# A change to a kernel

A Trainium2 kernel in raw Bass. Each change is traced through the code before it is run; then its result is given, and at the end why.

## The inputs

From the reference program:

~~~python
D_MODEL = 1024
BATCH = 1
SEQ = 256
DEPTH = 2
DEC_BATCH = 8
DEC_SEQ = 1
PAST_LEN = 2048
PAGE_SIZE = 128
LRU_WIDTH = D_MODEL
LRU_HEADS = 16
LRU_BLOCK = LRU_WIDTH // LRU_HEADS
CONV_A_WIDTH = 4
LRU_C = 8.0
SC_WIDTH = D_MODEL
CONV_B_WIDTH = 3
PLE_DIM = 256
D_FF = 3 * D_MODEL
N_EXPERTS = 8
TOP_K = 2
D_FF_EXPERT = 3 * D_MODEL // 2
N_DENSE = (DEPTH + 1) // 2
N_MOE = DEPTH // 2
EPS = 1e-6
IN_COLS = 2 * LRU_WIDTH + 3 * SC_WIDTH + 2 * D_MODEL
SPLIT_IDX = (LRU_WIDTH, 2 * LRU_WIDTH, 2 * LRU_WIDTH + SC_WIDTH,
             2 * LRU_WIDTH + 2 * SC_WIDTH, 2 * LRU_WIDTH + 3 * SC_WIDTH,
             2 * LRU_WIDTH + 3 * SC_WIDTH + D_MODEL)
kernel_name = "hawk_shortconv_parallel_hybrid_step"
~~~

The reference program's inputs, by name, type and shape:

~~~text
x_prompt: float32 [1, 256, 1024]
x_sample: float32 [8, 1, 1024]
state_lru_h: float32 [2, 8, 1024]
state_conv_a: float32 [2, 8, 3, 1024]
state_conv_b: float32 [2, 8, 2, 1024]
p_prompt: float32 [2, 1, 256, 256]
p_sample: float32 [2, 8, 1, 256]
norm_mix: float32 [2, 1024]
w_in: float32 [2, 1024, 7168]
conv_a_w: float32 [2, 4, 1024]
conv_a_b: float32 [2, 1024]
lru_wx: float32 [2, 16, 64, 64]
lru_bx: float32 [2, 1024]
lru_wa: float32 [2, 16, 64, 64]
lru_ba: float32 [2, 1024]
lru_lambda: float32 [2, 1024]
w_a_out: float32 [2, 1024, 1024]
conv_b_w: float32 [2, 3, 1024]
w_b_out: float32 [2, 1024, 1024]
w_o: float32 [2, 1024, 1024]
norm_ffn: float32 [2, 1024]
ffn_w_gu: float32 [1, 1024, 6144]
ffn_w_dn: float32 [1, 3072, 1024]
router: float32 [1, 1024, 8]
moe_w_gu: float32 [1, 8, 1024, 3072]
moe_w_dn: float32 [1, 8, 1536, 1024]
norm_ple: float32 [2, 1024]
w_ple_gate: float32 [2, 1024, 1024]
w_ple_proj: float32 [2, 256, 1024]
final_norm: float32 [1024]
~~~

## The kernel

This version passes the check below. Parts that the changes do not touch are left out, as marked.

~~~python
import math
from contextlib import ExitStack
import concourse.bass as bass
from concourse import mybir
F32 = mybir.dt.float32
F16 = mybir.dt.float16
ALU = mybir.AluOpType
ACT = mybir.ActivationFunctionType
AX = mybir.AxisListType
P = 128
SEQ, NSAMP, D, LAYERS = 256, 8, 1024, 2
T = SEQ + NSAMP
C = D // P
HEADS, HB = 16, 64
PLE, PC = 256, 2
FF, FE, NE = 3072, 1536, 8
EPS = 1e-6
WS, XS = 256.0, 16.0
UNSCALE = 1.0 / (WS * XS)
SLOTS = 4
# ... lines 21 to 27 stand in the diff
N_MIX = [0, MIX_U + (FFN_IT + 3) * SEC + SEC]
N_GU = N_MIX[0] + MIX_U
# ... lines 30 to 35 stand in the diff
A_EXT = 3 + T + 24
B_EXT = 2 + T + 16
def row_table():
    at, out = 0, {}
    for name, n in (("norm_mix", 2), ("conv_a_w", 8), ("conv_a_b", 2), ("lru_bx", 2), ("lru_ba", 2),
                    ("lru_lambda", 2), ("conv_b_w", 6), ("norm_ffn", 2), ("norm_ple", 2), ("final_norm", 1),
                    ("state_lru_h", 16), ("state_conv_a", 48), ("state_conv_b", 32)):
        out[name] = (at, n)
        at += n
# ... lines 45 to 51 stand in the diff
        def sb(name, shape, dt=F32):
            return ctx.enter_context(nc.sbuf_tensor(name, shape, dt))
        def sem(name):
            return ctx.enter_context(nc.semaphore(name))
        raw = sb("raw", [P, SLOTS, UNIT])
        wh = sb("wh", [P, SLOTS, UNIT], F16)
        wl = sb("wl", [P, SLOTS, UNIT], F16)
        h = sb("h", [P, C, T])
        xa = sb("xa", [P, C, A_EXT])
        ub = sb("ub", [P, C, B_EXT])
        ya = sb("ya", [P, C, T])
# ... lines 63 to 66 left out
        xn = sb("xn", [P, 2, C, T], F16)
        ga = sb("ga", [P, 2, C, T], F16)
        gb = sb("gb", [P, 2, C, T], F16)
# ... lines 70 to 72 left out
        ot = sb("ot", [P, 2, 2, T])
        var = sb("var", [P, T])
        std = sb("std", [P, T])
        rstd = sb("rstd", [P, T])
        rtmp = sb("rtmp", [P, T])
        ident = sb("ident", [P, P])
        ones = sb("ones", [P, P])
# ... lines 80 to 89 left out
        smq = sb("smq", [P, C, NSAMP])
        st = sb("st", [P, C, 30])
# ... lines 92 to 97 stand in the diff
        top = sb("top", [P, 3])
        den = sb("den", [P, 3])
        pr = sb("pr", [P, 3, NE])
# ... lines 101 to 105 left out
        hid = w1[:].rearrange("p a c t -> p (a c t)").bitcast(F16).rearrange("p (s c t) -> p s c t", s=2, c=24)
        w1_flat = w1[:].rearrange("p a c t -> p (a c t)")
        vrows = w1_flat[:, 0:D]
# ... lines 109 to 116 stand in the diff
        pair_u, pair_w = pair2[:, 0], pair2[:, 1]
        plew = side[:].rearrange("p a c n -> p (a c n)").rearrange("p (k n) -> p k n", k=PC)
        acc = ctx.enter_context(nc.psum_tensor("acc", [P, 4, 512], F32))
        aux = ctx.enter_context(nc.psum_tensor("aux", [P, 4, 512], F32))
        w_loaded = [sem(f"w_loaded{i}") for i in range(SLOTS)]
        hi_done, lo_done = sem("hi_done"), sem("lo_done")
        unit_mm = sem("unit_mm")
        evac_done = sem("evac_done")
        aux_full, aux_done = sem("aux_full"), sem("aux_done")
        ot_free, pair_free = sem("ot_free"), sem("pair_free")
        dv = sem("dv")
        vec_step, act_step = sem("vec_step"), sem("act_step")
        const_ready = sem("const_ready")
        small_loaded, x_loaded, p_loaded = sem("small_loaded"), sem("x_loaded"), sem("p_loaded")
        side_loaded = sem("side_loaded")
        sq_ready = sem("sq_ready")
        nf_ready, nh_ready, xn_ready = sem("nf_ready"), sem("nh_ready"), sem("xn_ready")
        ua_ready = sem("ua_ready")
# ... lines 135 to 144 stand in the diff
        AX_NORM, AX_GATES, AX_STATES, AX_PLE = [], [], [], []
        at = AX_P
        for l in range(LAYERS):
# ... lines 148 to 150 left out
            AX_NORM.append(AX_STATES[-1] + 1)
# ... lines 152 to 158 stand in the diff
        AX_NORM.append(at + 1)
# ... lines 160 to 162 left out
        def _(sp):
# ... lines 164 to 166 left out
            def load(n, src, slot, k, it=None, step=0):
                cols = src.shape[-1]
                if it is not None:
                    sp.wait_ge(hi_done, it * step + (n - LEAD))
                    sp.wait_ge(lo_done, it * step + (n - LEAD))
                elif n >= SLOTS:
                    sp.wait_ge(hi_done, n - LEAD)
                    sp.wait_ge(lo_done, n - LEAD)
                dst = raw[:, slot, 0:k * cols].rearrange("p (c m) -> p c m", c=k)
                sp.dma_start(dst, src).then_inc(w_loaded[slot], 16)
# ... lines 177 to 209 left out
            dn = a["moe_w_dn"][0].rearrange("e (c p) m -> p e c m", p=P)
            with sp.Fori(0, NE) as e:
                for u in range(MOE_GU):
                    col = (u % 2) * FE + (u // 2) * 256
# ... lines 214 to 221 stand in the diff
            sp.dma_start(o["y_prompt"][0, P:2 * P, :], yrows[:, 1, :]).then_inc(y_out, 16)
            sp.dma_start(o["y_sample"][:, 0, :], yrows[0:NSAMP, 2, :]).then_inc(y_out, 16)
            sp.wait_ge(y_out, 48)
        @block.gpsimd
        def _(pool):
            nc.gpsimd.memset(side[:], 0.0).then_inc(const_ready, 1)
            nc.gpsimd.memset(ident[:], 0.0).then_inc(const_ready, 1)
            nc.gpsimd.memset(ones[:], 1.0).then_inc(const_ready, 1)
            nc.gpsimd.memset(eps[:], EPS).then_inc(const_ready, 1)
            nc.gpsimd.memset(tiny[:], 1e-30).then_inc(const_ready, 1)
            nc.gpsimd.memset(xa[:, :, 0:3], 0.0).then_inc(const_ready, 1)
# ... lines 233 to 243 stand in the diff
                    for k in range(2):
                        at = k * HB
                        pool.dma_start(side[at:at + HB, g, :, at:at + HB], heads[k]).then_inc(side_loaded, 16)
# ... lines 247 to 250 left out
            for l in range(LAYERS):
# ... lines 252 to 254 left out
                for dst, r, n in ((o["conv_a_prompt"][l, 0], 0, 3), (o["conv_a_sample"][l, :, 2, :], 3, NSAMP),
                                  (o["conv_b_prompt"][l, 0], 11, 2), (o["conv_b_sample"][l, :, 1, :], 13, NSAMP),
                                  (o["lru_h_prompt"][l], 21, 1), (o["lru_h_sample"][l], 22, NSAMP)):
                    pool.dma_start(dst, rows[r:r + n, :]).then_inc(rows_out, 16)
# ... lines 259 to 266 stand in the diff
        def _(pe):
            ax = [0]
            def aux_bank():
                i = ax[0]
                ax[0] += 1
                if i >= 4:
                    pe.wait_ge(aux_done, i - 3)
                return aux[:, i % 4, :]
            def unit(n, slot, half, x, k_chunks, cols, x0=0, at=None, it=None, step=0):
                extra = 0 if it is None else it * step
                if it is not None:
                    pe.wait_ge(evac_done, extra + (n - 1))
                    pe.wait_ge(hi_done, extra + (n + 1))
# ... lines 280 to 286 stand in the diff
                tl = wl[:, slot, 0:k_chunks * cols].rearrange("p (c m) -> p c m", c=k_chunks)
                for m in range(cols // P):
                    bank = acc[:, 2 * half + m, 0:T]
# ... lines 290 to 306 left out
            def norm_stats():
                k = norms[0]
                norms[0] += 1
                bank = aux_bank()
                for c in range(C):
                    if c % 2 == 0:
# ... lines 313 to 319 stand in the diff
                for c in range(4):
                    last = nc.tensor.transpose(bank[:, c * P:c * P + N_ROWS], vrows[0:N_ROWS, (4 * g + c) * P:(4 * g + c + 1) * P],
                                               ident[0:N_ROWS, 0:N_ROWS])
                last.then_inc(aux_full, 1)
# ... lines 324 to 375 left out
            ple(0, N_PLE[0])
            mixer(1)
# ... lines 378 to 403 stand in the diff
            for t, (lo, n) in enumerate(((0, P), (P, P), (SEQ, NSAMP))):
                for g in range(2):
                    bank = aux_bank()
# ... lines 407 to 410 left out
        def _(act):
# ... lines 412 to 429 left out
            def aux_bank():
                i = ax[0]
                ax[0] += 1
                act.wait_ge(aux_full, i + 1)
                return aux[:, i % 4, :]
            def hi(n, size=UNIT, it=None, step=0, slot=None):
                s = n % SLOTS if slot is None else slot
                extra = 0 if it is None else it * step
                turn = 16 * (n // SLOTS + 1)
                act.wait_ge(w_loaded[s], turn if it is None else it * (16 * step // SLOTS) + turn)
                if n >= SLOTS:
                    act.wait_ge(unit_mm, (n - LEAD) if it is None else extra + (n - LEAD))
                nc.scalar.activation(wh[:, s, 0:size], raw[:, s, 0:size], ACT.Copy, scale=WS).then_inc(hi_done, 1)
            def psum_ready(n, it=None, step=0):
                act.wait_ge(unit_mm, n + 1 if it is None else it * step + (n + 1))
                return acc[:, 2 * (n % 2):2 * (n % 2) + 2, 0:T]
# ... lines 446 to 462 left out
            def evac(n, dst, func=ACT.Copy, scale=UNSCALE):
                nc.scalar.activation(dst, psum_ready(n), func, scale=scale).then_inc(evac_done, 1)
            def evac_ot(n):
                if ots[0] >= 2:
# ... lines 467 to 473 stand in the diff
                nc.scalar.activation(vec[:, 4 * g:4 * g + 4, 0:N_ROWS],
                                     aux_bank().rearrange("p (c r) -> p c r", c=4)[:, :, 0:N_ROWS],
                                     ACT.Copy).then_inc(aux_done, 1)
# ... lines 477 to 552 left out
            def gate_up(n, u, p, it, step, pairs):
                src = psum_ready(n, it, step)
                s = p % 2
                if u % 2 == 0:
                    act.wait_ge(pair_free, it * pairs + (prs[0] + p + 1))
                    nc.scalar.activation(pair_g[:, s], src, ACT.Copy, scale=UNSCALE)
                    nc.scalar.activation(pair_t[:, s], src, ACT.Tanh, scale=0.5 * UNSCALE).then_inc(evac_done, 1)
                else:
                    nc.scalar.activation(pair_u[:, s], src, ACT.Copy, scale=UNSCALE).then_inc(evac_done, 1)
# ... lines 562 to 573 left out
                    evac_ot(n)
            ple(0, N_PLE[0])
# ... lines 576 to 601 stand in the diff
                for g in range(2):
                    nc.scalar.activation(yrows[0:n, t, g * 512:(g + 1) * 512], aux_bank()[0:n, :],
                                         ACT.Copy).then_inc(aux_done, 1)
        @block.vector
        def _(vec_e):
# ... lines 607 to 610 left out
            def op(ins, s=dv, by=1):
                count[s] = count.get(s, 0) + by
                ins.then_inc(s, by)
                prev[0] = s
            def settle():
                s = prev[0]
                vec_e.wait_ge(s, count[s] if loop[0] is None else loop[0] * loop[1][s] + count[s])
            def lo(n, size=UNIT, it=None, step=0):
                s = n % SLOTS
                vec_e.wait_ge(hi_done, n + 1 if it is None else it * step + (n + 1))
# ... lines 621 to 627 stand in the diff
                vec_e.wait_ge(act_step, act_seen[0])
# ... lines 629 to 632 left out
            def square(i):
                op(V.tensor_tensor(sq[:, 2 * i:2 * i + 2, :], h[:, 2 * i:2 * i + 2, :], h[:, 2 * i:2 * i + 2, :],
                                   ALU.mult), sq_ready)
# ... lines 636 to 856 left out
            def ple(l, n):
                norm(v("norm_ple", l))
                vec_e.wait_ge(aux_done, AX_PLE[l])
                for u in range(SEC):
# ... lines 861 to 868 left out
                    op(V.scalar_tensor_tensor(out=h[:, s, :], in0=ya[:, s, :], scalar=0.5, in1=h[:, s, :],
# ... lines 870 to 889 stand in the diff
                    loop[:] = [it, rates]
                    body(it)
                loop[:] = [None, {}]
                for s, rate in rates.items():
                    assert count[s] - before.get(s, 0) == rate
                    count[s] += rate * (turns - 1)
# ... lines 896 to 905 left out
            for k in range(3):
                for u in range(SEC):
# ... lines 908 to 911 left out
                    if k == 2:
                        square(u)
# ... lines 914 to 919 stand in the diff
            op(V.tensor_tensor(pr[:], lg[:], top[:].unsqueeze(2).to_broadcast([P, 3, NE]), ALU.subtract), vec_step)
            for t in range(3):
# ... lines 922 to 928 left out
                op(V.tensor_tensor(cmp_a[:], cmp_a[:], cmp_b[:], ALU.add))
# ... lines 930 to 936 stand in the diff
            settle()
            op(V.tensor_reduce(den[:], pr[:], AX.X, ALU.add))
            settle()
            op(V.reciprocal(den[:], den[:]))
# ... lines 941 to 967 stand in the diff
        "w_in", "conv_a_w", "conv_a_b", "lru_wx", "lru_bx", "lru_wa", "lru_ba", "lru_lambda", "w_a_out", "conv_b_w",
        "w_b_out", "w_o", "norm_ffn", "ffn_w_gu", "ffn_w_dn", "router", "moe_w_gu", "moe_w_dn", "norm_ple",
# ... lines 970 to 989 left out
~~~

## The check

Each version is built for the chip and then run in the instruction-level simulator with its race detector on. The run must end, and the outputs must be finite and agree with the reference within bounds. A version can fail by a data race, a semaphore race, a deadlock, NaN or inf, wrong values, a read of memory that it has not written, or a refusal by the build. The simulator fills memory that was never written with NaN and refuses most reads of bytes that still belong to an earlier tile.

## Change 1, to the kernel above

~~~diff
--- before.py
+++ after.py
@@ -21,7 +21,12 @@
 UNIT = 2048
 LEAD = SLOTS - 1
 SEC = 4
-FFN_IT, MOE_GU, MOE_DN = FF // 512, 2 * FE // 256, D // P
+FFN_IT, MOE_GU, MOE_DN = FF // 512, 2 * FE // 256, 8
+EC = FE // P
+DN_K = EC // 4
+CAP = 96
+SPILLS = -(-T // CAP) - 1
+TOK = ((0, P), (P, P), (SEQ, NSAMP))
 MOE_U = MOE_GU + MOE_DN
 IN_SECTIONS = 7
 MIX_U = (IN_SECTIONS + 3) * SEC
@@ -30,6 +35,8 @@
 N_DN = N_GU + FFN_IT * SEC
 N_MOE = N_MIX[1] + MIX_U
 N_PLE = [N_DN + 3 * SEC, N_MOE + NE * MOE_U]
+MOE_EVAC = MOE_GU + 2
+UNCOUNTED = NE * (MOE_U - MOE_EVAC)
 N_END = N_PLE[1] + SEC
 IN_RUNS = [(1, 2, 1), (3, 1, 4), (4, 1, 3), (5, 2, 5)]
 GELU_C = math.sqrt(2.0 / math.pi)
@@ -45,7 +52,7 @@
     return out, at
 ROWS, N_ROWS = row_table()
 def moe_unit_size(u):
-    return UNIT if u % MOE_U < MOE_GU else 12 * P
+    return UNIT if u % MOE_U < MOE_GU else DN_K * 512
 def program(nc, a, o):
     ctx = ExitStack()
     with ctx:
@@ -92,6 +99,17 @@
         rows = sb("rows", [32, D])
         rt = sb("rt", [P, C, NE])
         lg = sb("lg", [P, 3, NE])
+        prs = sb("prs", [P, 3, NE + 1, 2], F16)
+        prs_e = sb("prs_e", [P, 3, 2], F16)
+        iota = sb("iota", [P, CAP])
+        slot_id = sb("slot_id", [P, 1])
+        pos = sb("pos", [P, 3, NE + 1])
+        over = sb("over", [NE, 1])
+        flag = sb("flag", [1, 1], mybir.dt.int32)
+        spare = sb("spare", [1, 1])
+        csr = sb("csr", [P, 2])
+        csl = sb("csl", [P, 1])
+        identh = sb("identh", [P, P], F16)
         cmp_a = sb("cmp_a", [P, NE, NE])
         cmp_b = sb("cmp_b", [P, NE, NE])
         rank = sb("rank", [P, 3, NE])
@@ -109,8 +127,23 @@
         xrows = w1_flat[:, D:D + 3 * D].rearrange("p (t n) -> p t n", t=3)
         prows = w1_flat[:, 4 * D:4 * D + 3 * LAYERS * PLE].rearrange("p (l t n) -> p l t n", l=LAYERS, t=3)
         yrows = w1_flat[:, 0:3 * D].rearrange("p (t n) -> p t n", t=3)
-        cx = w1_flat[:, 0:3 * NE * P].rearrange("p (t e n) -> p t e n", t=3, e=NE)
-        cb = ya
+        w1_half = w1_flat.bitcast(F16)
+        hid_e = w1_half[:, 0:2 * EC * CAP].rearrange("p (s c t) -> p s c t", s=2, c=EC)
+        at = 2 * EC * CAP
+        nt = w1_half[:, at:at + 6 * D].rearrange("p (s t n) -> p s t n", s=2, t=3)
+        at = (at + 6 * D) // 2
+        sel_f = w1_flat[:, at:at + T]
+        xg = ga[:].rearrange("p a c t -> p (a c t)")[:, 0:2 * C * CAP].rearrange("p (s c t) -> p s c t", s=2, c=C)
+        sel = ga[:].rearrange("p a c t -> p (a c t)")[:, 2 * C * CAP:2 * C * CAP + 3 * CAP].rearrange("p (t n) -> p t n", t=3)
+        ye = gb[:].rearrange("p a c t -> p (a c t)")[:, 0:2 * D].rearrange("p (s n) -> p s n", s=2)
+        sel_t = gb[:].rearrange("p a c t -> p (a c t)")[:, 2 * D:2 * D + T]
+        mask_t, cum = var[0:NE, :], rtmp[0:NE, :]
+        pb = ya
+        ow = xa[:].rearrange("p c t -> p (c t)")[:, 0:UNIT]
+        ub_flat = ub[:].rearrange("p c t -> p (c t)")
+        xg_f = ub_flat[:, 0:C * CAP].rearrange("p (c t) -> p c t", c=C)
+        hid_f = ub_flat[:, C * CAP:(C + EC) * CAP].rearrange("p (c t) -> p c t", c=EC)
+        y_f = ub_flat[:, (C + EC) * CAP:(C + EC) * CAP + P]
         pair = sa[:].rearrange("p (k s c) t -> p k s c t", k=2, s=2)
         pair_g, pair_t = pair[:, 0], pair[:, 1]
         pair2 = sg[:].rearrange("p (k s c) t -> p k s c t", k=2, s=2)
@@ -135,10 +168,20 @@
         ga_ready, gb_ready, xm_ready = sem("ga_ready"), sem("gb_ready"), sem("xm_ready")
         st_ready, rows_out = sem("st_ready"), sem("rows_out")
         hid_ready = sem("hid_ready")
-        cx_ready = sem("cx_ready")
+        mask_ready, pos_ready = sem("mask_ready"), sem("pos_ready")
+        sel_ready, selt_ready = sem("sel_ready"), sem("selt_ready")
+        gat_full, gat_done = sem("gat_full"), sem("gat_done")
+        sc_full, sc_done = sem("sc_full"), sem("sc_done")
+        csl_ready = sem("csl_ready")
+        ys_ready = sem("ys_ready")
+        sp_sel, sp_gat, sp_x, sp_csl = sem("sp_sel"), sem("sp_gat"), sem("sp_x"), sem("sp_csl")
+        sp_w, sp_used = sem("sp_w"), sem("sp_used")
+        sp_mm, sp_gu, sp_hid = sem("sp_mm"), sem("sp_gu"), sem("sp_hid")
+        sp_ye, sp_sc, sp_h, sp_pass = sem("sp_ye"), sem("sp_sc"), sem("sp_h"), sem("sp_pass")
         y_out, old_out = sem("y_out"), sem("old_out")
         def v(name, layer=0, k=0):
             return ROWS[name][0] + layer + k
+        N_CONST = 14 + NE
         AX_VEC = 2
         AX_H = AX_VEC + C
         AX_P = AX_H + LAYERS * PC
@@ -152,7 +195,10 @@
             at = AX_NORM[-1]
             if l == 1:
                 AX_LOGITS = at + 1
-                AX_CB = at = AX_LOGITS + NE
+                AX_NT = AX_LOGITS + 6
+                AX_MASK = AX_NT + 1
+                AX_POS = AX_MASK + 1
+                AX_PB = at = AX_POS + NE
             AX_NORM.append(at + 1)
             AX_PLE.append(AX_NORM[-1] + C)
             at = AX_PLE[-1]
@@ -214,8 +260,9 @@
                     load(n0 + u, gu[:, bass.ds(e, 1), :, col:col + 256].rearrange("p e c m -> p (e c) m"),
                          u % SLOTS, C, e, MOE_U)
                 for u in range(MOE_DN):
-                    load(n0 + MOE_GU + u, dn[:, bass.ds(e, 1), :, u * P:(u + 1) * P].rearrange("p e c m -> p (e c) m"),
-                         u % SLOTS, FE // P, e, MOE_U)
+                    half, k = u // 4, u % 4 * DN_K
+                    src = dn[:, bass.ds(e, 1), k:k + DN_K, half * 512:(half + 1) * 512]
+                    load(n0 + MOE_GU + u, src.rearrange("p e c m -> p (e c) m"), u % SLOTS, DN_K, e, MOE_U)
             matrix(a["w_ple_gate"][1], N_PLE[1])
             sp.wait_ge(aux_done, AX_OUT + 6)
             sp.dma_start(o["y_prompt"][0, 0:P, :], yrows[:, 0, :]).then_inc(y_out, 16)
@@ -233,11 +280,19 @@
             nc.gpsimd.memset(ub[:, :, 0:2], 0.0).then_inc(const_ready, 1)
             nc.gpsimd.memset(tri[:], 0.0).then_inc(const_ready, 1)
             nc.gpsimd.memset(lg[:], 0.0).then_inc(const_ready, 1)
-            pool.wait_ge(const_ready, 9)
+            nc.gpsimd.memset(pos[:], -1.0).then_inc(const_ready, 1)
+            nc.gpsimd.memset(prs[:], 0.0).then_inc(const_ready, 1)
+            nc.gpsimd.iota(iota[:], pattern=[[1, CAP]], base=0, channel_multiplier=0,
+                           allow_small_or_imprecise_dtypes=True).then_inc(const_ready, 1)
+            nc.gpsimd.iota(slot_id[:], pattern=[[0, 1]], base=0, channel_multiplier=1,
+                           allow_small_or_imprecise_dtypes=True).then_inc(const_ready, 1)
+            pool.wait_ge(const_ready, 13)
             nc.gpsimd.affine_select(out=ident[:], in_=ident[:], compare_op=ALU.not_equal, fill=1.0, base=0,
                                     pattern=[[-1, P]], channel_multiplier=1).then_inc(const_ready, 1)
             for e in range(1, NE):
                 nc.gpsimd.memset(tri[:, e, 0:e], 1.0).then_inc(const_ready, 1)
+            pool.wait_ge(const_ready, 14)
+            nc.gpsimd.tensor_copy(identh[:], ident[:]).then_inc(const_ready, 1)
             def side_gates(l):
                 for g, w in enumerate((a["lru_wx"], a["lru_wa"])):
                     heads = w[l].rearrange("(c two) i j -> two i c j", two=2)
@@ -259,8 +314,31 @@
                 if l + 1 < LAYERS:
                     pool.wait_ge(aux_full, AX_PLE[l])
                     nc.gpsimd.memset(side[:], 0.0).then_inc(const_ready, 1)
-                    pool.wait_ge(const_ready, 18)
+                    pool.wait_ge(const_ready, N_CONST + 1)
                     side_gates(l + 1)
+            pool.wait_ge(aux_done, AX_POS)
+            spilled = pool.value_load(flag[0:1, 0:1], min_val=0, max_val=1)
+            gu = a["moe_w_gu"][0].rearrange("e (c p) (g j m) -> p e g j c m", p=P, g=2, j=EC)
+            dn = a["moe_w_dn"][0].rearrange("e (c p) (j m) -> p e j c m", p=P, j=C)
+            with pool.If(spilled > 0):
+                with pool.Fori(0, SPILLS) as p:
+                    with pool.Fori(0, NE) as e:
+                        with pool.Fori(0, EC) as j:
+                            pool.wait_ge(sp_used, (p * NE + e) * (EC + C) + (j + 1))
+                            for g in range(2):
+                                src = gu[:, bass.ds(e, 1), g, bass.ds(j, 1), :, :]
+                                pool.dma_start(ow[:, g * 1024:(g + 1) * 1024].rearrange("p (c m) -> p c m", c=C),
+                                               src.rearrange("p e j c m -> p (e j c) m")).then_inc(sp_w, 16)
+                        with pool.Fori(0, C) as j:
+                            pool.wait_ge(sp_used, (p * NE + e) * (EC + C) + (j + (EC + 1)))
+                            src = dn[:, bass.ds(e, 1), bass.ds(j, 1), :, :]
+                            for g in range(2):
+                                c = EC // 2
+                                pool.dma_start(ow[:, g * c * P:(g + 1) * c * P].rearrange("p (c m) -> p c m", c=c),
+                                               src[:, :, :, g * c:(g + 1) * c].rearrange("p e j c m -> p (e j c) m")
+                                               ).then_inc(sp_w, 16)
+            with pool.Else():
+                pool.nop()
             pool.wait_ge(rows_out, 16 * 6 * LAYERS)
             pool.wait_ge(old_out, 32 * LAYERS)
         @block.tensor
@@ -280,7 +358,7 @@
                     pe.wait_ge(lo_done, extra + (n + 1))
                 else:
                     if n >= 2:
-                        pe.wait_ge(evac_done, n - 1)
+                        pe.wait_ge(evac_done, n - 1 - (UNCOUNTED if n >= N_PLE[1] else 0))
                     pe.wait_ge(hi_done, n + 1)
                     pe.wait_ge(lo_done, n + 1)
                 th = wh[:, slot, 0:k_chunks * cols].rearrange("p (c m) -> p c m", c=k_chunks)
@@ -313,7 +391,7 @@
                         pe.wait_ge(sq_ready, 4 * k + c // 2 + 1)
                     last = nc.tensor.matmul(bank[:, 0:T], ones[:], sq[:, c, :], start=(c == 0), stop=(c == C - 1))
                 last.then_inc(aux_full, 1)
-            pe.wait_ge(const_ready, 17)
+            pe.wait_ge(const_ready, N_CONST)
             pe.wait_ge(small_loaded, 16 * (len(ROWS) + 1))
             for g in range(2):
                 bank = aux_bank()
@@ -378,26 +456,145 @@
             norm_stats()
             pe.wait_ge(xn_ready, 4 * 5)
             bank = aux_bank()
-            for t, (lo, n) in enumerate(((0, P), (P, P), (SEQ, NSAMP))):
+            for t, (lo, n) in enumerate(TOK):
                 for c in range(C):
                     last = nc.tensor.matmul(bank[0:n, t * NE:(t + 1) * NE], nf[:, c, lo:lo + n], rt[:, c, :],
                                             start=(c == 0), stop=(c == C - 1))
             last.then_inc(aux_full, 1)
-            pe.wait_ge(cx_ready, 1)
+            for s in range(2):
+                for t, (lo, n) in enumerate(TOK):
+                    bank = aux_bank().bitcast(F16)
+                    for c in range(C):
+                        last = nc.tensor.transpose(bank[0:n, c * P:(c + 1) * P], xn[:, s, c, lo:lo + n], identh[:])
+                    last.then_inc(aux_full, 1)
+            pe.wait_ge(mask_ready, 1)
+            bank = aux_bank()
+            for t, (lo, n) in enumerate(TOK):
+                last = nc.tensor.transpose(bank[0:NE, lo:lo + n], rank[0:n, t, :], ident[0:n, 0:n])
+            last.then_inc(aux_full, 1)
+            pe.wait_ge(pos_ready, 1)
+            bank = aux_bank()
+            for t, (lo, n) in enumerate(TOK):
+                nc.tensor.transpose(bank[0:n, t * NE:(t + 1) * NE], cum[:, lo:lo + n], ident[0:NE, 0:NE])
+            nc.tensor.matmul(bank[0:1, 3 * NE:3 * NE + 1], over[:], ones[0:NE, 0:1], start=True,
+                             stop=True).then_inc(aux_full, 1)
             for e in range(NE):
                 bank = aux_bank()
-                for t, (lo, n) in enumerate(((0, P), (P, P), (SEQ, NSAMP))):
-                    last = nc.tensor.matmul(bank[:, lo:lo + n], cx[0:n, t, e, :], ident[0:n, 0:n], start=True, stop=True)
-                last.then_inc(aux_full, 1)
-            n0 = N_MOE
+                nc.tensor.matmul(bank[0:CAP, 0:T], ident[0:NE, e:e + 1].to_broadcast([NE, CAP]), cum, start=True,
+                                 stop=True).then_inc(aux_full, 1)
+            pe.wait_ge(aux_done, AX_PB)
+            spilled = pe.value_load(flag[0:1, 0:1], min_val=0, max_val=1)
+            with pe.If(spilled > 0):
+                with pe.Fori(0, SPILLS) as p:
+                    with pe.Fori(0, NE) as e:
+                        q = p * NE + e
+                        pe.wait_ge(sp_sel, q + 1)
+                        pe.wait_ge(sp_h, q * C + 1)
+                        for c in range(C):
+                            bank = aux[:, c // 4, (c % 4) * CAP:(c % 4 + 1) * CAP]
+                            for i in range(6):
+                                t, n = i // 2, TOK[i // 2][1]
+                                nc.tensor.matmul(bank, nt[0:n, i % 2, t, c * P:(c + 1) * P], sel[0:n, t, :],
+                                                 start=(i == 0), stop=(i == 5))
+                        for t, (_, n) in enumerate(TOK):
+                            last = nc.tensor.matmul(aux[0:CAP, 2, 0:2], sel[0:n, t, :], prs_e[0:n, t, :],
+                                                    start=(t == 0), stop=(t == 2))
+                        last.then_inc(sp_gat, 1)
+                        with pe.Fori(0, EC) as j:
+                            pe.wait_ge(sp_x, q + 1)
+                            pe.wait_ge(sp_w, (q * (EC + C) + j) * 32 + 32)
+                            pe.wait_ge(sp_gu, q * EC + (j + 1))
+                            for g in range(2):
+                                for k in range(C):
+                                    w = ow[:, g * 1024 + k * P:g * 1024 + (k + 1) * P]
+                                    last = nc.tensor.matmul(acc[:, g, 0:CAP], w, xg_f[:, k, :], start=(k == 0),
+                                                            stop=(k == C - 1))
+                            last.then_inc(sp_used, 1)
+                        with pe.Fori(0, C) as j:
+                            pe.wait_ge(sp_hid, (q + 1) * EC + 1)
+                            pe.wait_ge(sp_w, (q * (EC + C) + j) * 32 + (EC + 1) * 32)
+                            for k in range(EC):
+                                last = nc.tensor.matmul(acc[0:CAP, 2, 0:P], hid_f[:, k, :], ow[:, k * P:(k + 1) * P],
+                                                        start=(k == 0), stop=(k == EC - 1))
+                            last.then_inc(sp_used, 1)
+                            pe.wait_ge(sp_ye, q * C + (j + 1))
+                            pe.wait_ge(sp_h, q * C + (j + 1))
+                            nc.tensor.matmul(acc[:, 3, 0:T], y_f[0:CAP, :], sel_f[0:CAP, :], start=True,
+                                             stop=True).then_inc(sp_sc, 1)
+                pe.wait_ge(sp_h, SPILLS * NE * C + 1)
+            with pe.Else():
+                pe.nop()
+            def gather(adds):
+                for g in range(4):
+                    pe.wait_ge(sc_done, adds(g + 5))
+                    for c in (2 * g, 2 * g + 1):
+                        for s in range(2):
+                            at = (c % 2 * 2 + s) * CAP
+                            for t, (_, n) in enumerate(TOK):
+                                last = nc.tensor.matmul(aux[:, g, at:at + CAP], nt[0:n, s, t, c * P:(c + 1) * P],
+                                                        sel[0:n, t, :], start=(t == 0), stop=(t == 2))
+                    if g == 3:
+                        for t, (_, n) in enumerate(TOK):
+                            last = nc.tensor.matmul(aux[0:CAP, g, 4 * CAP:4 * CAP + 2], sel[0:n, t, :], prs_e[0:n, t, :],
+                                                    start=(t == 0), stop=(t == 2))
+                    last.then_inc(gat_full, 1)
+            def scatter(chunks, free):
+                for c in chunks:
+                    free(c)
+                    nc.tensor.matmul(aux[:, c % 4, 0:T], ye[0:CAP, 0, c * P:(c + 1) * P], sel_t[0:CAP, :],
+                                     start=True, stop=False)
+                    nc.tensor.matmul(aux[:, c % 4, 0:T], ye[0:CAP, 1, c * P:(c + 1) * P], sel_t[0:CAP, :],
+                                     start=False, stop=True).then_inc(sc_full, 1)
+            pe.wait_ge(sel_ready, 1)
+            gather(lambda i: i)
             with pe.Fori(0, NE) as e:
+                pe.wait_ge(gat_done, e * 4 + 4)
                 for u in range(MOE_GU):
-                    unit(n0 + u, u % SLOTS, u % 2, xn, C, 256, it=e, step=MOE_U)
+                    n = N_MOE + u
+                    pe.wait_ge(evac_done, e * MOE_EVAC + (n - 1))
+                    pe.wait_ge(hi_done, e * MOE_U + (n + 1))
+                    pe.wait_ge(lo_done, e * MOE_U + (n + 1))
+                    th = wh[:, u % SLOTS, :].rearrange("p (c m) -> p c m", c=C)
+                    tl = wl[:, u % SLOTS, :].rearrange("p (c m) -> p c m", c=C)
+                    for m in range(2):
+                        bank = acc[:, u % 2, m * CAP:(m + 1) * CAP]
+                        for k in range(C):
+                            hi, lo = th[:, k, m * P:(m + 1) * P], tl[:, k, m * P:(m + 1) * P]
+                            nc.tensor.matmul(bank, hi, xg[:, 0, k, :], start=(k == 0), stop=False)
+                            nc.tensor.matmul(bank, hi, xg[:, 1, k, :], start=False, stop=False)
+                            last = nc.tensor.matmul(bank, lo, xg[:, 0, k, :], start=False, stop=(k == C - 1))
+                    last.then_inc(unit_mm, 1)
+                    if u == 1:
+                        pe.wait_ge(ys_ready, e * 2 + 2)
+                        pe.wait_ge(selt_ready, e + 1)
+                        scatter(range(4), lambda i: None)
+                    if u == 3:
+                        scatter(range(4, 8), lambda i: pe.wait_ge(sc_done, e * 8 + (8 + i - 3)))
+                pe.wait_ge(sel_ready, e + 2)
+                gather(lambda i: e * 8 + (i + 8))
                 for u in range(MOE_DN):
-                    at = None
-                    if u == 0:
-                        at = {2 * i: (hid_ready, e * 6 + (12 + i + 1)) for i in range(6)}
-                    unit(n0 + MOE_GU + u, u % SLOTS, u % 2, hid, FE // P, P, at=at, it=e, step=MOE_U)
+                    n = N_MOE + MOE_GU + u
+                    half, k0 = u // 4, u % 4 * DN_K
+                    pe.wait_ge(hi_done, e * MOE_U + (n + 1))
+                    pe.wait_ge(lo_done, e * MOE_U + (n + 1))
+                    if k0 == 0:
+                        pe.wait_ge(ys_ready, e * 2 + (half + 1))
+                    th = wh[:, u % SLOTS, 0:DN_K * 512].rearrange("p (c m) -> p c m", c=DN_K)
+                    tl = wl[:, u % SLOTS, 0:DN_K * 512].rearrange("p (c m) -> p c m", c=DN_K)
+                    for k in range(DN_K):
+                        if half == 0 and (k0 + k) % 2 == 0:
+                            pe.wait_ge(hid_ready, e * 6 + (FFN_IT * 2 + (k0 + k) // 2 + 1))
+                        bank = acc[0:CAP, 2 + half, :]
+                        first, end = k0 + k == 0, k0 + k == EC - 1
+                        nc.tensor.matmul(bank, hid_e[:, 0, k0 + k, :], th[:, k, :], start=first, stop=False)
+                        nc.tensor.matmul(bank, hid_e[:, 0, k0 + k, :], tl[:, k, :], start=False, stop=False)
+                        last = nc.tensor.matmul(bank, hid_e[:, 1, k0 + k, :], th[:, k, :], start=False, stop=end)
+                    last.then_inc(unit_mm, 1)
+            pe.wait_ge(ys_ready, 2 * NE + 2)
+            pe.wait_ge(selt_ready, NE + 1)
+            pe.wait_ge(gat_done, 4 * NE + 4)
+            scatter(range(8), lambda i: pe.wait_ge(sc_done, 8 + 8 * NE + i - 3) if i >= 4 else None)
+            pe.wait_ge(sc_done, 8 * NE + 16)
             ple(1, N_PLE[1])
             norm_stats()
             pe.wait_ge(nf_ready, 4 * 7)
@@ -467,7 +664,7 @@
                     act.wait_ge(ot_free, ots[0] - 1)
                 evac(n, ot[:, ots[0] % 2])
                 ots[0] += 1
-            act.wait_ge(const_ready, 17)
+            act.wait_ge(const_ready, N_CONST)
             for n in range(LEAD):
                 hi(n)
             for g in range(2):
@@ -576,26 +773,88 @@
             mixer(1)
             stats()
             norm_hi()
-            nc.scalar.activation(lg[:, 0:2, :], aux_bank()[:, 0:2 * NE].rearrange("p (t e) -> p t e", e=NE), ACT.Copy)
-            nc.scalar.activation(lg[0:NSAMP, 2, :], aux[0:NSAMP, (ax[0] - 1) % 4, 2 * NE:3 * NE],
-                                 ACT.Copy).then_inc(aux_done, 1)
+            bank = aux_bank()
+            nc.scalar.activation(lg[:, 0:2, :], bank[:, 0:2 * NE].rearrange("p (t e) -> p t e", e=NE), ACT.Copy)
+            nc.scalar.activation(lg[0:NSAMP, 2, :], bank[0:NSAMP, 2 * NE:3 * NE], ACT.Copy).then_inc(aux_done, 1)
+            def rows_of_tokens(fills):
+                for i in fills:
+                    n = TOK[i % 3][1]
+                    nc.scalar.activation(nt[0:n, i // 3, i % 3, :], aux_bank().bitcast(F16)[0:n, :],
+                                         ACT.Copy).then_inc(aux_done, 1)
+            rows_of_tokens(range(4))
             from_vector()
             nc.scalar.activation(pr[:], pr[:], ACT.Exp).then_inc(*tell())
+            rows_of_tokens(range(4, 6))
+            nc.scalar.activation(mask_t, aux_bank()[0:NE, 0:T], ACT.Copy).then_inc(aux_done, 1)
+            bank = aux_bank()
+            for t, (_, n) in enumerate(TOK):
+                nc.scalar.activation(pos[0:n, t, 0:NE], bank[0:n, t * NE:(t + 1) * NE], ACT.Copy)
+            nc.scalar.activation(flag[:], bank[0:1, 3 * NE:3 * NE + 1], ACT.Sign).then_inc(aux_done, 1)
             for e in range(NE):
-                nc.scalar.activation(cb[:, e, :], aux_bank()[:, 0:T], ACT.Copy).then_inc(aux_done, 1)
-            n0 = N_MOE
-            ot0 = ots[0]
+                nc.scalar.activation(pb[0:CAP, e, :], aux_bank()[0:CAP, 0:T], ACT.Copy).then_inc(aux_done, 1)
+            act.wait_ge(aux_done, AX_POS)
+            spilled = act.value_load(flag[0:1, 0:1], min_val=0, max_val=1)
+            with act.If(spilled > 0):
+                with act.Fori(0, SPILLS) as p:
+                    with act.Fori(0, NE) as e:
+                        q = p * NE + e
+                        act.wait_ge(sp_gat, q + 1)
+                        for g in range(2):
+                            nc.scalar.activation(xg_f[:, 4 * g:4 * g + 4, :],
+                                                 aux[:, g, 0:4 * CAP].rearrange("p (c t) -> p c t", c=4),
+                                                 ACT.Copy, scale=1.0 / XS)
+                        nc.scalar.activation(csr[0:CAP, :], aux[0:CAP, 2, 0:2], ACT.Copy).then_inc(sp_x, 1)
+                        with act.Fori(0, EC) as j:
+                            act.wait_ge(sp_used, q * (EC + C) + (j + 2))
+                            act.wait_ge(sp_hid, q * EC + (j + 1))
+                            nc.scalar.activation(pair_g[:, 0, 0, 0:CAP], acc[:, 0, 0:CAP], ACT.Copy)
+                            nc.scalar.activation(pair_t[:, 0, 0, 0:CAP], acc[:, 0, 0:CAP], ACT.Tanh, scale=0.5)
+                            nc.scalar.activation(pair_u[:, 0, 0, 0:CAP], acc[:, 1, 0:CAP],
+                                                 ACT.Copy).then_inc(sp_gu, 1)
+                        with act.Fori(0, C) as j:
+                            act.wait_ge(sp_csl, q + 1)
+                            act.wait_ge(sp_used, q * (EC + C) + (j + (EC + 2)))
+                            nc.scalar.activation(y_f[0:CAP, :], acc[0:CAP, 2, 0:P], ACT.Identity,
+                                                 scale=csl[0:CAP, :]).then_inc(sp_ye, 1)
+                            act.wait_ge(sp_sc, q * C + (j + 1))
+            with act.Else():
+                act.nop()
+            def gathered(fills, seen):
+                for g in fills:
+                    act.wait_ge(gat_full, seen(g + 1))
+                    last = nc.scalar.activation(xg[:, :, 2 * g:2 * g + 2, :].rearrange("p s c t -> p c s t"),
+                                                aux[:, g, 0:4 * CAP].rearrange("p (c s t) -> p c s t", c=2, s=2),
+                                                ACT.Copy)
+                    if g == 3:
+                        last = nc.scalar.activation(csr[0:CAP, :], aux[0:CAP, g, 4 * CAP:4 * CAP + 2], ACT.Copy)
+                    last.then_inc(gat_done, 1)
+            gathered(range(4), lambda i: i)
             with act.Fori(0, NE) as e:
                 for u in range(MOE_GU):
-                    hi(n0 + u + LEAD, moe_unit_size(u + LEAD), e, MOE_U)
-                    gate_up(n0 + u, u, u // 2, e, MOE_U, 6)
+                    n = N_MOE + u
+                    hi(n + LEAD, moe_unit_size(u + LEAD), e, MOE_U)
+                    act.wait_ge(unit_mm, e * MOE_U + (n + 1))
+                    src = acc[:, u % 2, 0:2 * CAP].rearrange("p (c t) -> p c t", c=2)
+                    k = u // 2 % 2
+                    if u % 2 == 0:
+                        act.wait_ge(pair_free, e * 6 + (2 * FFN_IT + u // 2 + 1))
+                        nc.scalar.activation(pair_g[:, k, :, 0:CAP], src, ACT.Copy, scale=UNSCALE)
+                        nc.scalar.activation(pair_t[:, k, :, 0:CAP], src, ACT.Tanh,
+                                             scale=0.5 * UNSCALE).then_inc(evac_done, 1)
+                    else:
+                        nc.scalar.activation(pair_u[:, k, :, 0:CAP], src, ACT.Copy, scale=UNSCALE).then_inc(evac_done, 1)
                 for u in range(MOE_DN):
-                    hi(n0 + MOE_GU + u + LEAD, moe_unit_size(MOE_GU + u + LEAD), e, MOE_U)
-                    src = psum_ready(n0 + MOE_GU + u, e, MOE_U)
-                    act.wait_ge(ot_free, e * MOE_DN + (ot0 + u - 1))
-                    nc.scalar.activation(ot[:, (ot0 + u) % 2, 0, :], src[:, 0, :], ACT.Copy,
-                                         scale=UNSCALE).then_inc(evac_done, 1)
-            ots[0] += NE * MOE_DN
+                    n = N_MOE + MOE_GU + u
+                    hi(n + LEAD, moe_unit_size(MOE_GU + u + LEAD), e, MOE_U)
+                    if u < 2:
+                        gathered((2 * u, 2 * u + 1), lambda i: e * 4 + (i + 4))
+                    if u in (4, 7):
+                        half = u // 5
+                        act.wait_ge(unit_mm, e * MOE_U + (N_MOE + MOE_GU + 4 * half + 4))
+                        act.wait_ge(csl_ready, e + 1)
+                        act.wait_ge(sc_full, e * 8 + 8)
+                        nc.scalar.activation(ye[0:CAP, 0, half * 512:(half + 1) * 512], acc[0:CAP, 2 + half, :],
+                                             ACT.Identity, scale=csl[0:CAP, :]).then_inc(evac_done, 1)
             ple(1, N_PLE[1])
             stats()
             for t, n in enumerate((P, P, NSAMP)):
@@ -621,7 +880,8 @@
                 op(V.scalar_tensor_tensor(out=wl[:, s, 0:size], in0=raw[:, s, 0:size], scalar=WS,
                                           in1=wh[:, s, 0:size], op0=ALU.mult, op1=ALU.subtract), lo_done)
             def evacuated(n, it=None, step=0):
-                vec_e.wait_ge(evac_done, n + 1 if it is None else it * step + (n + 1))
+                n += 1 - (UNCOUNTED if n >= N_PLE[1] else 0)
+                vec_e.wait_ge(evac_done, n if it is None else it * step + n)
             act_seen = [0]
             def from_scalar():
                 act_seen[0] += 1
@@ -870,20 +1130,15 @@
                                               op0=ALU.mult, op1=ALU.add))
                     settle()
                     square(u)
-            def hidden(p, dst_hi, dst_lo, weight=None):
-                k = p % 2
-                op(V.scalar_tensor_tensor(out=pair_w[:, k], in0=pair_t[:, k], scalar=1.0, in1=pair_g[:, k],
-                                          op0=ALU.add, op1=ALU.mult))
-                settle()
-                if weight is not None:
-                    op(V.tensor_tensor(pair_w[:, k], pair_w[:, k], weight, ALU.mult))
-                    settle()
-                op(V.scalar_tensor_tensor(out=pair_w[:, k], in0=pair_w[:, k], scalar=0.5 * XS, in1=pair_u[:, k],
-                                          op0=ALU.mult, op1=ALU.mult), pair_free)
-                settle()
-                op(V.tensor_copy(dst_hi, pair_w[:, k]))
-                settle()
-                op(V.tensor_tensor(dst_lo, pair_w[:, k], dst_hi, ALU.subtract), hid_ready)
+            def hidden(p, dst_hi, dst_lo, n=T):
+                w, t, g, u = (x[:, p % 2, :, 0:n] for x in (pair_w, pair_t, pair_g, pair_u))
+                op(V.scalar_tensor_tensor(out=w, in0=t, scalar=1.0, in1=g, op0=ALU.add, op1=ALU.mult))
+                settle()
+                op(V.scalar_tensor_tensor(out=w, in0=w, scalar=0.5 * XS, in1=u, op0=ALU.mult, op1=ALU.mult), pair_free)
+                settle()
+                op(V.tensor_copy(dst_hi, w))
+                settle()
+                op(V.tensor_tensor(dst_lo, w, dst_hi, ALU.subtract), hid_ready)
             def run_loop(turns, rates, body):
                 before = dict(count)
                 with vec_e.Fori(0, turns) as it:
@@ -914,6 +1169,8 @@
             ple(0, N_PLE[0])
             mixer(1)
             norm(v("norm_ffn", 1))
+            op(V.memset(ye[0:CAP], 0.0), ys_ready, 2)
+            op(V.memset(sel_t[0:CAP, :], 0.0), selt_ready)
             vec_e.wait_ge(aux_done, AX_LOGITS)
             op(V.tensor_reduce(top[:], lg[:], AX.X, ALU.max))
             settle()
@@ -930,7 +1187,7 @@
                 settle()
                 op(V.tensor_reduce(rank[:, t, :], cmp_a[:], AX.X, ALU.add))
                 settle()
-            op(V.tensor_scalar(rank[:], rank[:], 1.5, None, ALU.is_lt))
+            op(V.tensor_scalar(rank[:], rank[:], 1.5, None, ALU.is_lt), mask_ready)
             settle()
             from_scalar()
             op(V.tensor_tensor(pr[:], pr[:], rank[:], ALU.mult))
@@ -941,27 +1198,105 @@
             settle()
             op(V.tensor_tensor(pr[:], pr[:], den[:].unsqueeze(2).to_broadcast([P, 3, NE]), ALU.mult))
             settle()
-            op(V.tensor_copy(cx.rearrange("p t e n -> p (t e) n"),
-                             pr[:].rearrange("p t e -> p (t e)").unsqueeze(2).to_broadcast([P, 3 * NE, P])), cx_ready)
-            vec_e.wait_ge(aux_done, AX_CB)
+            op(V.tensor_scalar(prs[:, :, 0:NE, 0], pr[:], XS, None, ALU.mult))
+            settle()
+            op(V.scalar_tensor_tensor(out=prs[:, :, 0:NE, 1], in0=pr[:], scalar=XS, in1=prs[:, :, 0:NE, 0],
+                                      op0=ALU.mult, op1=ALU.subtract))
+            vec_e.wait_ge(aux_done, AX_MASK)
+            op(V.tensor_tensor_scan(out=cum, data0=mask_t, data1=mask_t, initial=0.0, op0=ALU.add, op1=ALU.max))
+            settle()
+            op(V.tensor_scalar(over[:], cum[:, T - 1:T], float(CAP), None, ALU.is_gt))
+            op(V.tensor_tensor(cum, cum, mask_t, ALU.mult))
+            settle()
+            op(V.tensor_scalar(cum, cum, -1.0, None, ALU.add), pos_ready)
+            def one_hot(e, sig):
+                for t in range(3):
+                    op(V.tensor_scalar(sel[:, t, :], iota[:], pos[:, t, bass.ds(e, 1)], None, ALU.is_equal))
+                op(V.tensor_copy(prs_e[:], prs[:, :, bass.ds(e, 1), :].rearrange("p t e s -> p t (e s)")), sig)
+            vec_e.wait_ge(aux_done, AX_POS)
+            vec_e.wait_ge(aux_done, AX_PB)
+            spilled = vec_e.value_load(flag[0:1, 0:1], min_val=0, max_val=1)
+            with vec_e.If(spilled > 0):
+                for s in (sp_gu, sp_hid, sp_h, sp_used):
+                    V.memset(spare[:], 0.0).then_inc(s, 1)
+                with vec_e.Fori(0, SPILLS) as p:
+                    V.tensor_scalar(pos[:], pos[:], -float(CAP), None, ALU.add)
+                    V.tensor_scalar(pb[0:CAP], pb[0:CAP], -float(CAP), None, ALU.add).then_inc(sp_pass, 1)
+                    with vec_e.Fori(0, NE) as e:
+                        q = p * NE + e
+                        vec_e.wait_ge(sp_pass, p + 1)
+                        for t in range(3):
+                            V.tensor_scalar(sel[:, t, :], iota[:], pos[:, t, bass.ds(e, 1)], None, ALU.is_equal)
+                        V.tensor_copy(prs_e[:], prs[:, :, bass.ds(e, 1), :].rearrange("p t e s -> p t (e s)"))
+                        V.tensor_scalar(sel_f[0:CAP, :], pb[0:CAP, bass.ds(e, 1), :].rearrange("p e t -> p (e t)"),
+                                        slot_id[0:CAP, :], None, ALU.is_equal).then_inc(sp_sel, 1)
+                        vec_e.wait_ge(sp_x, q + 1)
+                        V.scalar_tensor_tensor(out=csl[0:CAP, :], in0=csr[0:CAP, 0:1], scalar=1.0, in1=csr[0:CAP, 1:2],
+                                               op0=ALU.mult, op1=ALU.add).then_inc(sp_csl, 1)
+                        with vec_e.Fori(0, EC) as j:
+                            vec_e.wait_ge(sp_gu, q * EC + (j + 2))
+                            V.scalar_tensor_tensor(out=pair_w[:, 0, 0, 0:CAP], in0=pair_t[:, 0, 0, 0:CAP], scalar=1.0,
+                                                   in1=pair_g[:, 0, 0, 0:CAP], op0=ALU.add,
+                                                   op1=ALU.mult).then_inc(sp_mm, 1)
+                            vec_e.wait_ge(sp_mm, q * EC + (j + 1))
+                            dst = hid_f[:, bass.ds(j, 1), :].rearrange("p c t -> p (c t)")
+                            V.scalar_tensor_tensor(out=dst, in0=pair_w[:, 0, 0, 0:CAP], scalar=0.5,
+                                                   in1=pair_u[:, 0, 0, 0:CAP], op0=ALU.mult,
+                                                   op1=ALU.mult).then_inc(sp_hid, 1)
+                        with vec_e.Fori(0, C) as j:
+                            vec_e.wait_ge(sp_sc, q * C + (j + 1))
+                            hc = h[:, bass.ds(j, 1), :].rearrange("p c t -> p (c t)")
+                            V.scalar_tensor_tensor(out=hc, in0=acc[:, 3, 0:T], scalar=1.0 / XS, in1=hc,
+                                                   op0=ALU.mult, op1=ALU.add).then_inc(sp_h, 1)
+                V.tensor_scalar(pos[:], pos[:], float(CAP * SPILLS), None, ALU.add)
+                V.tensor_scalar(pb[0:CAP], pb[0:CAP], float(CAP * SPILLS), None, ALU.add).then_inc(sp_pass, 1)
+                vec_e.wait_ge(sp_pass, SPILLS + 1)
+            with vec_e.Else():
+                vec_e.nop()
+            def slot_weights():
+                op(V.tensor_tensor(csl[0:CAP, :], csr[0:CAP, 0:1], csr[0:CAP, 1:2], ALU.add))
+                settle()
+                op(V.tensor_scalar(csl[0:CAP, :], csl[0:CAP, :], UNSCALE, None, ALU.mult), csl_ready)
+            def add_scattered(c, seen):
+                vec_e.wait_ge(sc_full, seen(c + 1))
+                op(V.scalar_tensor_tensor(out=h[:, c, :], in0=aux[:, c % 4, 0:T], scalar=1.0 / XS, in1=h[:, c, :],
+                                          op0=ALU.mult, op1=ALU.add), sc_done)
+            op(V.memset(spare[:], 0.0), sc_done, 8)
+            one_hot(0, sel_ready)
+            vec_e.wait_ge(gat_done, 4)
+            slot_weights()
             def expert(e):
                 for u in range(MOE_U):
                     n = N_MOE + u
                     lo(n + LEAD, moe_unit_size(u + LEAD), e, MOE_U)
                     if u < MOE_GU and u % 2:
-                        evacuated(n, e, MOE_U)
                         p = u // 2
-                        hidden(p, hid[:, 0, 2 * p:2 * p + 2, :], hid[:, 1, 2 * p:2 * p + 2, :],
-                               cb[:, bass.ds(e, 1), :].to_broadcast([P, 2, T]))
-                    if u >= MOE_GU:
-                        evacuated(n, e, MOE_U)
-                        c = u - MOE_GU
-                        op(V.tensor_tensor(h[:, c, :], h[:, c, :], ot[:, (ots[0] + c) % 2, 0, :], ALU.add), ot_free)
-            run_loop(NE, {lo_done: MOE_U, dv: 3 * 6, pair_free: 6, hid_ready: 6, ot_free: MOE_DN}, expert)
-            ots[0] += NE * MOE_DN
-            settle()
-            for i in range(C // 2):
-                square(i)
+                        vec_e.wait_ge(evac_done, e * MOE_EVAC + (n + 1))
+                        hidden(p, hid_e[:, 0, 2 * p:2 * p + 2, :], hid_e[:, 1, 2 * p:2 * p + 2, :], CAP)
+                    if 2 <= u < 6:
+                        for c in (2 * u - 4, 2 * u - 3):
+                            add_scattered(c, lambda i: e * 8 + i)
+                    if u == 6:
+                        op(V.tensor_scalar(sel_t[0:CAP, :], pb[0:CAP, bass.ds(e, 1), :].rearrange("p e t -> p (e t)"),
+                                           slot_id[0:CAP, :], None, ALU.is_equal), selt_ready)
+                    if u == 7:
+                        one_hot(e + 1, sel_ready)
+                    if u in (MOE_GU + 5, MOE_U - 1):
+                        half = (u - MOE_GU) // 6
+                        vec_e.wait_ge(evac_done, e * MOE_EVAC + (N_MOE + MOE_GU + half + 1))
+                        s = slice(half * 512, (half + 1) * 512)
+                        op(V.scalar_tensor_tensor(out=ye[0:CAP, 1, s], in0=acc[0:CAP, 2 + half, :],
+                                                  scalar=csl[0:CAP, :], in1=ye[0:CAP, 0, s],
+                                                  op0=ALU.mult, op1=ALU.subtract), ys_ready)
+                vec_e.wait_ge(gat_done, e * 4 + 8)
+                slot_weights()
+            run_loop(NE, {lo_done: MOE_U, dv: 2 * 6 + 3 + 1, pair_free: 6, hid_ready: 6, ys_ready: 2, sc_done: 8,
+                          selt_ready: 1, sel_ready: 1, csl_ready: 1}, expert)
+            for c in range(C):
+                add_scattered(c, lambda i: NE * 8 + i)
+                if c % 2:
+                    settle()
+                    square(c // 2)
             ple(1, N_PLE[1])
             norm(v("final_norm"), split=False)
 _INS = ["x_prompt", "x_sample", "state_lru_h", "state_conv_a", "state_conv_b", "p_prompt", "p_sample", "norm_mix",
~~~

### Trace

1. The diff in order.
 - Constants: `DN_K`=3, `CAP`=96, `SPILLS`=2, `MOE_U`=20, `MOE_EVAC`=14, `UNCOUNTED`=48.
 - New SBUF: `prs`, `prs_e`, `iota`, `slot_id`, `pos`, `over`, `flag`, `csr`, `csl`, `identh`.
 - New views on `w1` (`hid_e`, `nt`, `sel_f`), `ga` (`xg`, `sel`), `gb` (`ye`, `sel_t`), `xa` (`ow`), `ub`, `var`, `rtmp`, `ya` (`pb`).
 - New semaphores, and aux fill numbers `AX_NT` to `AX_PB`.
 - SP: down weights in 3x512 pieces. Pool: more constants, spill weight DMAs.
 - PE: token rows, mask, positions, spill branch, gather, scatter, expert loop. ACT and DVE: the matching halves.

2. View bounds. `hid_e` takes 2·12·96=2304 halves; `nt` takes 6144 more, to 8448 halves = 4224 floats; `sel_f` ends at 4488. The `prows` view of `w1` already reaches 5632. `xg`+`sel` = 1536+288 of 4224 halves in `ga`. `ye`+`sel_t` = 2048+264 of 4224 in `gb`. `ow` 2048 of 8·291=2328; the `ub` views 1920+128=2048 of 8·282=2256. All fit. The new tensors add little over 1 KiB per partition.

3. `const_ready`. Nine old memsets plus `pos`, `prs` and two iotas give 13; affine_select 14; seven `tri` memsets 21; `identh` 22 = `14 + NE`. Could `pool.wait_ge(const_ready, 14)` be met by a `tri` memset instead of affine_select? Each Q7 takes its instructions in order and an instruction completes when all eight cores are done, so affine_select completes first. The layer wait 23 replaces 18 consistently.

4. Routing fills. After logits PE makes six token-row fills, mask, positions, then eight `pb` fills: 6+1+1+8, as the `AX_` constants say. ACT drains four row fills before `from_vector()`; DVE's `vec_step` subtraction depends only on logits, so no cycle. PE waits `mask_ready`, which DVE signals before `from_scalar()`. The fp16 transpose fills 1024 halves = one 2 KiB bank, with even unit-step runs, the form the Trainium skill's PSUM page calls exact for 2-byte transposes.

5. Positions. The scan gives (mask+state) max mask, a running count; `cum*mask-1` gives the slot, or -1. `over` is read from `cum` before the in-place multiply on the same queue, and the following settle waits on `dv` for both. `pos_ready` then releases PE. Column 8 of `pos` stays -1 and of `prs` 0, so `one_hot(e + 1)` at e=7 selects nothing and stays in bounds. `pos` rows 8..127 of block 2 are memset.

6. Gate/up in trip e. PE waits `evac_done` ≥ 14e+n-1 for bank `acc[u%2]`, last used by unit n-2, whose evacuation makes exactly 14e+n-1. The two m groups share a bank, but the first ends before the second's start. `pair_free` 6e+12+p+1 keeps the old form. `hid_ready` 6e+12+k/2+1 matches six per trip. `dv` per trip: 2·6 in `hidden`, 3 in `one_hot`, 1 in `slot_weights` = 16, as the rate says.

7. Down. Unit halves accumulate over u=0..3 and 4..7 in banks 2 and 3. Can PE overwrite bank 2 while DVE reads it? PE waits `ys_ready` 2e+half+1; the start memset gave 2, so for e=1 half 0 it needs 3, DVE's first read of trip 0; half 1 needs 4, the second. ACT's read precedes DVE's through `evac_done` 14e+N_MOE+13 and +14. ACT at u=4 waits four units, and at u=7 `7 // 5`=1 waits eight. Closed.

8. Scatter and gather in the aux banks. `sc_done` starts at 8. Trip e: chunks 0..3 go after `gat_done` 4e+4, so ACT has emptied all four banks. Chunk 4 waits 8e+9, which chunk 0's addition makes; chunk 7 waits 8e+12. The next gather's bank g waits 8e+g+13, made by chunk 4+g. At e=7 the last is 72; the final eight bring 80 = `8 * NE + 16`. No PSUM overlap remains.

9. One-hot buffers. DVE rewrites `sel_t` at u=6 after consuming all eight chunks at u=2..5, so PE has finished reading it. `sel` and `prs_e` at u=7 follow `gat_done` 4e+4, waited at the previous trip's end or before the loop. ACT rewrites `csr` in down u=1 of trip e; DVE's read of the earlier `csr` preceded this trip's `pair_free` increments, which ACT waited on at u=4. `csl` is rewritten after ACT's last use, seen through `evac_done`. `ye` is rewritten after `sc_full` 8e+8. `hid_e` is rewritten after the second half's evacuation. `xg` is rewritten after `gat_full`, issued behind the gate units on PE.

10. Deadlock on trip 0? PE u=4 needs `lo` from DVE u=1, before any scatter wait. Chunks 4..7 follow u=3, whose weights came from DVE u=0, and need only additions at DVE u=2 and u=3. The gather needs `sel_ready` from DVE u=7. ACT's down u=0 and u=1 collect it after `hi`, which needs the gate units finished and, at u=1, down unit 0 too. DVE u=17 waits for half 0, evacuated at ACT u=4; DVE u=19 for half 1 at ACT u=7. All progress.

11. Spill branch, if `flag` is 1. `sp_used` starts at 1; Pool waits 20q+j+1, then 20q+j+13. PE waits 32 per weight block. PE's `sp_gu` 12q+j+1, ACT's `sp_hid` 12q+j+1 and DVE's `sp_gu` 12q+j+2 alternate. `sp_h` ends at 2·8·8+1=129, which PE waits for. ACT waits `sp_sc` before reusing `y_f`. Two engines raise `sp_used`, but PE's first increment needs `sp_w`, hence Pool having seen the initial one. `pos` and `pb` are shifted back by 192. Both paths give ordered accesses.

12. Scale. `xn` carries XS and weights WS, removed at ACT by UNSCALE; hidden is XS·value; down gives WS·XS·y; `csl` is XS·weight·UNSCALE; the add multiplies by 1/XS. The result is weight·y. Empty slots carry zero inputs, and unmatched tokens get zero one-hot columns.

13. After the loop. MoE now adds 112 to `evac_done` for 160 units; 48 is subtracted for n ≥ N_PLE[1] in both `unit` and `evacuated`. `ot_free` and `ots` lose 64 on both sides, an even number. The final squares follow a settle on `sc_done`.

14. Operand legality. Pool touches no PSUM. PSUM writes are fp32 or fp16 transposes. DVE takes one PSUM tensor per instruction. Two points stay open: `pos[:, t, bass.ds(e, 1)]` is a pointer scalar at a register offset, and the Trainium skill does not say whether that is encodable; and `prs` is also the name of a counter in ACT's `prs[0]`, whose definition is left out.

15. No fault is met on any schedule. The riskiest new access is the sharing of aux banks by gather and scatter, closed by `pe.wait_ge(sc_done, adds(g + 5))` and `pe.wait_ge(gat_done, e * 4 + 4)`. The forecast is a pass; a build refusal over the register-offset scalar is the main remaining doubt.

Verdict before the run: it passes the check (chance of passing: 77 in 100).

### Result

The version failed with a data race.

~~~text
RaceCondition: Single-core race (core 0)
WRITE(rtmp) without proper synchronization with prior op READ(rtmp) which is DVE instruction #652, but this WRITE is only synchronized with DVE instructions through #651.
Prior Instruction I-8597 : DVE TensorScalarPtr wait:S[dv]>=354 out=[dt.float32@over_set:[[1, 8], [1, 1]]] in=[dt.float32@rtmp_set+263:[[264, 8], [1, 1]], 96] op0=AluOpType.is_gt reverse0=False op1=AluOpType.bypass reverse1=False apply_transpose=False is_tensor_scalar_addr=False is_scalar_tensor_tensor=False is_tensor_tensor_scan=False negate_second_output=False  update:S[dv]++1
Current Instruction I-8598 : DVE TensorTensor out=[dt.float32@rtmp_set:[[264, 8], [1, 264]]] in=[dt.float32@rtmp_set:[[264, 8], [1, 264]], dt.float32@var_set:[[264, 8], [1, 264]]] op=AluOpType.mult  update:S[dv]++1
~~~

## Trying a fix

Step 5 took queue order and a later `settle()` as enough, but that wait stands after the multiply. Prior DVE #652 computes `over` from the last column of `rtmp`, alias `cum`. The current multiply overwrites all of `cum` and is synchronized only through #651, the scan. The added `over` line has no wait behind it, so `settle()` must stand between the two.
The same slip recurs. At `u == MOE_U - 1` DVE reads `csl` for `ye`; `slot_weights()` then rewrites it, after a wait on `gat_done` alone, which does not follow that read. `settle()` there waits for `ys_ready` at 2e+4, which that read raises. The spill branch writes `spare` four times with no wait; waiting on each raised semaphore orders them.

~~~diff
--- before.py
+++ after.py
@@ -1207,4 +1207,5 @@
             settle()
             op(V.tensor_scalar(over[:], cum[:, T - 1:T], float(CAP), None, ALU.is_gt))
+            settle()
             op(V.tensor_tensor(cum, cum, mask_t, ALU.mult))
             settle()
@@ -1220,4 +1221,5 @@
                 for s in (sp_gu, sp_hid, sp_h, sp_used):
                     V.memset(spare[:], 0.0).then_inc(s, 1)
+                    vec_e.wait_ge(s, 1)
                 with vec_e.Fori(0, SPILLS) as p:
                     V.tensor_scalar(pos[:], pos[:], -float(CAP), None, ALU.add)
@@ -1290,4 +1292,5 @@
                                                   op0=ALU.mult, op1=ALU.subtract), ys_ready)
                 vec_e.wait_ge(gat_done, e * 4 + 8)
+                settle()
                 slot_weights()
             run_loop(NE, {lo_done: MOE_U, dv: 2 * 6 + 3 + 1, pair_free: 6, hid_ready: 6, ys_ready: 2, sc_done: 8,
~~~

The multiply now starts after the `over` read, and `csl` is rewritten only after its last reader. The new waits count only increments issued earlier on the same queue, so they add no deadlock, and no counter rate changes. The first race stopped the run before the expert loop, so a race there, in the spill branch or behind left-out lines could still show, as could a numerical error. That keeps the chance moderate to good. Chance of passing: 76 in 100.

The patched version passed the check.

The run confirms the first `settle()` as the cure for the reported race; on a chip the version was not run. The `csl` and `spare` hunks were never run alone, and nothing printed shows whether `flag` opened the spill branch. No printed line reads `spare`, so its four waits are more order than the values need.

## Why change 1 failed

The rule that decides the case comes from the message: a VectorE write needs a wait that covers an earlier VectorE read of the same bytes, or an explicit drain, even on one engine. `op` only increments a semaphore, and the wait comes from `settle()`. Nothing protected these lines before the change, because it added `over`, `cum` and `csl` itself.

On a chip the harm is doubtful. The Trainium skill's VectorE page measures unwaited read-after-write as stale, which is another hazard than this write-after-read. The queue is strict FIFO, and the reader takes one element while column 263 is the multiply's last, so likely only the checker objects.

The trace in hindsight. Step 5 met the exact pair and closed it wrongly: "`over` is read from `cum` before the in-place multiply on the same queue, and the following settle waits on `dv` for both." That settle orders only the final `-1.0` add. The neighbouring lines showed the gap: a `settle()` stands between the scan and `over`, and again after the multiply, but none between `over` and the multiply; the patched version adds it.

Step 9 missed the sibling. It orders the `csl` rewrite only against "ACT's last use", although a DVE line with `scalar=csl[0:CAP, :]` comes just before `slot_weights()` at the trip's end. Step 11's "Both paths give ordered accesses" is too wide: the spill branch writes `spare` four times with no wait between the writes, and the `csl` rewrite in the expert loop is unordered on both paths. Step 15's "No fault is met on any schedule" fell with step 5.

Step 2's "little over 1 KiB" is not shown: the eleven new tensors, with `spare`, which step 1 leaves out, sum to 896 bytes per partition, and no printed line gives their padding. The waits in steps 6 to 8 hold, though step 6's "exactly" fails at u=0 and u=1 of later trips, where the wait is two counts stronger than the bank needs.

To carry over. When a change adds DVE operations that overwrite a buffer, in place or not, check each write against earlier DVE reads of the same bytes, scalar operands included, and require between the two a wait that covers the read, or an explicit drain; a `settle()` placed after the write does not serve.
